# A change to a kernel

A Trainium2 kernel in Tile. Each change is traced through the code before it is run; then its result is given, and at the end why.

## The inputs

From the reference program:

~~~python
D_MODEL = 1024
BATCH = 1
SEQ = 512
DEPTH = 2
D_MIX = D_MODEL
LRU_WIDTH = D_MIX // 2
LRU_BLOCKS = 8
LRU_BLOCK = LRU_WIDTH // LRU_BLOCKS
LRU_CONV = 4
LRU_C = 8.0
RET_HEADS = 4
RET_WIDTH = D_MIX // 4
RET_HEAD_DIM = RET_WIDTH // RET_HEADS
RET_CHUNK = 128
ROPE_BASE = 10000.0
HG_HEADS = 4
HG_WIDTH = D_MIX // 4
HG_HEAD_DIM = HG_WIDTH // HG_HEADS
HG_CHUNK = 64
IN_SPLITS = [LRU_WIDTH, LRU_WIDTH] + [RET_WIDTH] * 4 + [HG_WIDTH] * 4
IN_COLS = sum(IN_SPLITS)
D_FF = ((8 * D_MODEL // 3 + 255) // 256) * 256
FFN_CONV = 3
NORM_EPS = 1e-6
kernel_name = "hymba_style_rglru_retention_hgrn2_convffn"
_drawn_inputs = setup_inputs
def setup_inputs(seed: int = 0) -> dict:
    key = jax.random.key(seed)
    ks = jax.random.split(key, 24)
    f32 = jnp.float32
    nrm = lambda k, shape, s: jax.random.normal(k, shape, f32) * s
    u = jax.random.uniform(ks[9], (DEPTH, LRU_WIDTH), f32, 0.9, 0.999)
    a0 = u ** (1.0 / LRU_C)
    lam = jnp.log(a0) - jnp.log1p(-a0)
    return {
        "x": nrm(ks[0], (BATCH, SEQ, D_MODEL), 1.0),
        "norm1_w": 1.0 + nrm(ks[1], (DEPTH, D_MODEL), 0.02),
        "w_in": nrm(ks[2], (DEPTH, D_MODEL, IN_COLS), D_MODEL ** -0.5),
        "lru_conv_w": nrm(ks[3], (DEPTH, LRU_CONV, LRU_WIDTH), LRU_CONV ** -0.5),
        "lru_conv_b": nrm(ks[4], (DEPTH, LRU_WIDTH), 0.01),
        "lru_wa": nrm(ks[5], (DEPTH, LRU_BLOCKS, LRU_BLOCK, LRU_BLOCK), LRU_BLOCK ** -0.5),
        "lru_ba": nrm(ks[6], (DEPTH, LRU_WIDTH), 0.01),
        "lru_wx": nrm(ks[7], (DEPTH, LRU_BLOCKS, LRU_BLOCK, LRU_BLOCK), LRU_BLOCK ** -0.5),
        "lru_bx": nrm(ks[8], (DEPTH, LRU_WIDTH), 0.01),
        "lru_lambda": lam,
        "ret_norm_w": 1.0 + nrm(ks[10], (DEPTH, RET_WIDTH), 0.02),
        "hg_lower_bounds": nrm(ks[11], (DEPTH, HG_WIDTH), 0.5),
        "hg_norm_w": 1.0 + nrm(ks[12], (DEPTH, HG_WIDTH), 0.02),
        "w_out": nrm(ks[13], (DEPTH, D_MIX, D_MODEL), D_MIX ** -0.5),
        "norm2_w": 1.0 + nrm(ks[14], (DEPTH, D_MODEL), 0.02),
        "ffn_w_up": nrm(ks[15], (DEPTH, D_MODEL, 2 * D_FF), D_MODEL ** -0.5),
        "ffn_conv_w": nrm(ks[16], (DEPTH, FFN_CONV, 2 * D_FF), FFN_CONV ** -0.5),
        "ffn_conv_b": nrm(ks[17], (DEPTH, 2 * D_FF), 0.01),
        "ffn_w_down": nrm(ks[18], (DEPTH, D_FF, D_MODEL), D_FF ** -0.5),
        "final_norm_w": 1.0 + nrm(ks[19], (D_MODEL,), 0.02),
    }
def setup_inputs(seed=0):
    import zlib
    import numpy as np
    out = dict(_drawn_inputs(seed))
    spreads = {}
    factors = {'lru_ba': 64.0,
     'lru_bx': 64.0,
     'ret_norm_w': 6.514,
     'hg_lower_bounds': 2.922,
     'hg_norm_w': 6.799,
     'norm2_w': 2.776,
     'ffn_conv_b': 5.553,
     'final_norm_w': 8.037,
     'lru_conv_b': 4.355}
    for name, (base, spread) in spreads.items():
        noise = np.random.default_rng([zlib.crc32(name.encode()), seed]).standard_normal(out[name].shape)
        drawn = base * np.exp(spread * noise) if base else spread * noise
        out[name] = __import__('jax').numpy.asarray(drawn.astype(out[name].dtype))
    for name, factor in factors.items():
        out[name] = (out[name] * factor).astype(out[name].dtype)
    return out
~~~

## The kernel

This version passes the check below. Parts that the changes do not touch are left out, as marked.

~~~python
from contextlib import ExitStack
import concourse.bass as bass
import concourse.tile as tile
from concourse import mybir
from concourse._compat import with_exitstack
F32 = mybir.dt.float32
F32R = mybir.dt.float32r
U8 = mybir.dt.uint8
I32 = mybir.dt.int32
AF = mybir.ActivationFunctionType
ALU = mybir.AluOpType
PSUM = bass.MemoryType.PSUM
S = 512
D = 1024
DEPTH = 2
KD = D // 128
NC = S // 128
NU = 22
GROUPS = [6, 6, 6, 4]
LEVELS = [1, 2, 4, 8, 16, 32, 64]
EPS = 1e-6
NRAW = 3
NMM = 4
# ... lines 24 to 31 left out
for _n, _w in (
    ("n1", 8), ("n2", 8), ("lcw", 16), ("lcb", 4), ("lba", 4), ("lbx", 4), ("lam", 4),
    ("rnw", 2), ("hnw", 2), ("lb", 2), ("fcw", 132), ("fcb", 44),
):
    PCOLS[_n] = _o
    _o += _w
PL = _o
CCOLS = {}
# ... lines 40 to 46 stand in the diff
CW = _o
MW = CCOLS["mask"][1] + 128
CSMALL = CCOLS["cos"][0]
WCOL = {"lx": 0, "lg": 512, "hg": 2816, "rg": 1792}
# ... lines 51 to 62 stand in the diff
YORDER = [6, 7, 4, 5, 0, 1, 2, 3]
class Flow:
    def __init__(self):
        self.now = 0.0
        self.mark = 0.0
        self.last = None
        self.free = {}
        self.dma = 0.0
        self.chains = []
        self.count = 0
    def spawn(self, gen, delay=0.0):
        self.chains.append([self.now + delay, self.count, None, gen])
        self.count += 1
    def later(self, delay, fn):
# ... lines 77 to 80 left out
        self.spawn(gen(), delay)
    def op(self, eng, cost):
        t = max(self.mark if eng != self.last else self.now, self.free.get(eng, 0.0)) + cost
        if eng == self.last:
            t += 0.12
        self.free[eng] = t
        self.last = eng
        self.mark = max(self.mark, t + HOP)
    def pe(self, cost):
        self.now += cost
        self.mark = max(self.mark, self.now + HOP)
    def load(self, nbytes):
        self.dma = max(self.dma, self.now + 1.6) + nbytes / 358e3
        return self.dma + 0.3
    def step(self):
        while True:
            ready = [c for c in self.chains if c[0] <= self.now and (c[2] is None or c[2]())]
# ... lines 98 to 100 left out
            self.mark, self.last = self.now, None
# ... lines 102 to 106 left out
            if callable(w):
                c[2] = w
                c[0] = self.now
            else:
                c[2] = None
                c[0] = self.mark if w is None else self.now + w
    def advance(self):
        t = [c[0] for c in self.chains if c[0] > self.now]
        assert t, "nothing to wait for"
        self.now = min(t)
    def run(self, main):
        for w in main:
# ... lines 119 to 123 left out
            self.mark, self.last = self.now, None
# ... lines 125 to 128 left out
class Timed:
# ... lines 130 to 132 left out
    def __getattr__(self, op):
        fn = getattr(self.eng, op)
        def call(*args, **kw):
            n = 1
            for d in (args[0] if args else kw["out"]).shape[1:]:
                n *= d
            ptr = any(hasattr(kw.get(a), "shape") for a in ("scale", "bias", "scalar1", "scalar"))
            if self.name == "A":
                c = 0.1 + n * 0.83e-3 + (0.1 if ptr else 0.0)
                t = self.TABLE.get(str(kw["func"]).split(".")[-1])
                if t and t != self.table:
# ... lines 144 to 150 stand in the diff
            return fn(*args, **kw)
        return call
class Slots:
    def __init__(self, n):
        self.n = n
    def free(self):
        return self.n > 0
    def take(self):
        if not self.n:
            yield self.free
        while not self.n:
            yield self.free
        self.n -= 1
    def give(self):
        self.n += 1
@with_exitstack
def kernel_body(ctx, tc, x_in, win, wout, wup, wdn, lruw, params, consts, out):
    nc = tc.nc
    low = ctx.enter_context(tc.tile_pool(name="low", bufs=1, reuse_waits="tile"))
    const = ctx.enter_context(tc.tile_pool(name="const", bufs=1))
    low.tile([128, 2944], F32, name="spare")
    xpool = ctx.enter_context(tc.tile_pool(name="xp", bufs=1))
    xwpool = ctx.enter_context(tc.tile_pool(name="xwp", bufs=1))
    rpool = ctx.enter_context(tc.tile_pool(name="rp", bufs=1))
    rawp = ctx.enter_context(tc.tile_pool(name="raw", bufs=NRAW))
    wp = ctx.enter_context(tc.tile_pool(name="wp", bufs=4))
    mm_ps = ctx.enter_context(tc.tile_pool(name="mm", bufs=NMM, space=PSUM))
    sm_ps = ctx.enter_context(tc.tile_pool(name="sm", bufs=8 - NMM, space=PSUM))
    ctx.enter_context(tc.manual_schedule())
    fl = Flow()
    T = nc.tensor
    V, A, G = Timed(fl, "V", nc.vector), Timed(fl, "A", nc.scalar), Timed(fl, "G", nc.gpsimd)
    mm = Slots(NMM)
    sm = Slots(8 - NMM)
# ... lines 185 to 188 left out
    msk = const.tile([128, len(LEVELS) - 1, 32], U8, name="msk")
    lamc = const.tile([128, DEPTH, 4, 3], F32, name="lamc")
    lbc = const.tile([128, DEPTH, 2, 2], F32, name="lbc")
    const.tile([128, 32], F32, name="pad")
    rpool.tile([128, 32], F32, name="pad")
    hmean = const.tile([128, 128], F32R, name="hmean")
    ones = const.tile([128, 128], F32R, name="ones")
    eps = const.tile([128, 1], F32, name="eps")
    x = [xpool.tile([128, S], F32, name=f"x{k}") for k in range(KD)]
    def cc(name):
# ... lines 199 to 205 stand in the diff
        return prm[:, o:o + n]
    starts = [sum(GROUPS[:i]) for i in range(len(GROUPS))]
    UPS = [[t for u in range(starts[g], starts[g] + GROUPS[g]) for t in (u, u + NU)] for g in range(len(GROUPS))]
    FFN = [("u", 0), ("u", 1), ("d", 0), ("u", 2), ("d", 1), ("u", 3), ("d", 2), ("d", 3)]
    wlist = []
    for l in range(DEPTH):
        wlist += [win[l, i] for i in range(len(WIN))]
        wlist += [wout[l, m] for m in range(KD)]
        for kind, g in FFN:
            if kind == "u":
# ... lines 216 to 224 left out
    def fetch():
        i = pos["raw"]
        if i < NW:
            pos["raw"] += 1
            w = wlist[i].shape[1]
            etas[i] = fl.load(128 * 4 * w)
# ... lines 231 to 236 left out
    def split_w(i):
        if i not in raws:
            yield lambda: i in raws
        if etas[i] > fl.now:
            yield etas[i] - fl.now
        raw = raws.pop(i)
        w = wlist[i].shape[1]
# ... lines 244 to 249 left out
        A.activation(out=wh[:, 0:w], in_=raw[:, 0:w], func=AF.Copy)
        yield None
        V.tensor_tensor(out=wl[:, 0:w], in0=raw[:, 0:w], in1=wh[:, 0:w].bitcast(F32), op=ALU.subtract)
        fetch()
        ready[i] = (wh, wl)
    def next_w(ahead=2):
        i = pos["use"]
        pos["use"] += 1
        while pos["prep"] < NW and pos["prep"] <= i + ahead and (pos["prep"] < HELD or i >= HELD - 2):
            fl.spawn(prep())
            fl.step()
# ... lines 261 to 263 left out
    def mm3(ps, ah, al, bh, bl, start, stop, cost=0.648):
# ... lines 265 to 267 left out
        fl.pe(cost)
    def small(cost, **kw):
        T.matmul(**kw)
        fl.pe(cost)
    def psum(shape, name):
        yield from sm.take()
        return sm_ps.tile(shape, F32, name=name, tag="sm")
    def drop(slots):
        fl.later(fl.mark - fl.now, slots.give)
    def rsqrt_cols(pool, ps, shape, name, bufs=1, out=None):
        v = pool.tile(shape, F32, name=f"{name}_v", bufs=bufs)
        r = pool.tile(shape, F32, name=f"{name}_rc", bufs=bufs)
        t = pool.tile(shape, F32, name=f"{name}_nt", bufs=bufs)
        V.tensor_scalar(out=v, in0=ps, scalar1=EPS, scalar2=None, op0=ALU.add)
        V.tensor_scalar(out=r.bitcast(I32), in0=v.bitcast(I32), scalar1=1, scalar2=None,
                        op0=ALU.logical_shift_right)
        V.tensor_scalar(out=r.bitcast(I32), in0=r.bitcast(I32), scalar1=-1, scalar2=0x5F3759DF,
                        op0=ALU.mult, op1=ALU.add)
        for i in range(3):
            V.tensor_tensor(out=t, in0=r, in1=r, op=ALU.mult)
            V.scalar_tensor_tensor(out=t, in0=t, scalar=-0.5, in1=v, op0=ALU.mult, op1=ALU.mult)
            if i == 2 and out is not None:
                t, r = (a.unsqueeze(len(shape)).to_broadcast(shape + [out.shape[-1]]) for a in (t, r))
# ... lines 291 to 293 left out
    def rsqrt_wide(sq, r, tile_of, weights, name):
        h, lo = tile_of(F32R, 0), tile_of(F32R, 1)
        A.activation(out=h, in_=sq, func=AF.Copy)
        yield None
        V.tensor_tensor(out=lo, in0=sq, in1=h.bitcast(F32), op=ALU.subtract)
        yield None
        ps = yield from psum([128, S], name)
        small(0.216, out=ps, lhsT=weights, rhs=h, start=True, stop=False)
        small(0.216, out=ps, lhsT=weights, rhs=lo, start=False, stop=True)
        yield None
        A.activation(out=r, in_=ps, func=AF.Ln, bias=eps)
        yield None
        A.activation(out=r, in_=r, func=AF.Exp, scale=-0.5)
        yield None
        t = sq
        A.activation(out=t, in_=r, func=AF.Square)
        yield None
        V.scalar_tensor_tensor(out=t, in0=ps, scalar=EPS, in1=t, op0=ALU.add, op1=ALU.mult)
        drop(sm)
        V.scalar_tensor_tensor(out=r, in0=t, scalar=-3.0, in1=r, op0=ALU.add, op1=ALU.mult)
# ... lines 314 to 319 left out
        n.nw, n.h, n.lo, n.sq, n.rb = nw, {}, {}, 0, None
# ... lines 321 to 326 left out
        A.activation(out=h, in_=x[k], func=AF.Copy, scale=n.nw(k))
        yield None
        V.scalar_tensor_tensor(out=lo, in0=x[k], scalar=n.nw(k), in1=h.bitcast(F32),
                               op0=ALU.mult, op1=ALU.subtract)
# ... lines 331 to 333 left out
    def square_x(n, k):
# ... lines 335 to 338 left out
        else:
            sq = rpool.tile([128, S], F32, name="sq", bufs=3)
# ... lines 341 to 350 left out
            yield from rsqrt_wide(n.ssq, v, lambda t, i: rpool.tile([128, S], t, name="sq", bufs=3), ones, "rms_ps")
            n.rb = v
            return
        ps = yield from psum([128, NC], "rms_ps")
# ... lines 355 to 361 left out
        ps = yield from psum([128, S], "rms_rps")
# ... lines 363 to 366 left out
        A.activation(out=rb, in_=ps, func=AF.Copy)
# ... lines 368 to 407 left out
        V.tensor_tensor(out=mx, in0=p0, in1=p1, op=ALU.max)
        ex = tp.tile([128, 2, 2], F32, name="sm_e")
        V.tensor_tensor(out=ex[:, 0, :], in0=p0, in1=mx, op=ALU.subtract)
        V.tensor_tensor(out=ex[:, 1, :], in0=p1, in1=mx, op=ALU.subtract)
        A.activation(out=ex, in_=ex, func=AF.Exp)
        V.tensor_tensor(out=mx, in0=ex[:, 0, :], in1=ex[:, 1, :], op=ALU.add)
        V.reciprocal(out=mx, in_=mx)
        for l in range(DEPTH):
            V.tensor_tensor(out=ex[:, l, :], in0=ex[:, l, :], in1=mx, op=ALU.mult)
        V.tensor_tensor(out=ex[:, 1, :], in0=ex[:, 0, :], in1=ex[:, 1, :], op=ALU.add)
# ... lines 418 to 454 left out
    def mixers(l, n):
        ms = ExitStack()
        mp = ms.enter_context(tc.tile_pool(name=f"mix{l}", bufs=1, reuse_waits="tile"))
        ps_of, evt = {}, set()
        y = {}
        sqs = Slots(2)
        def has(key):
            return lambda: key in evt
        def evac(key):
            yield lambda: key in ps_of and n.rb is not None
            yield from ev.take()
            t = mp.tile([128, S], F32, name="ev", bufs=NEV)
            V.tensor_tensor(out=t, in0=ps_of.pop(key), in1=n.rb, op=ALU.mult)
            drop(mm)
            yield None
            return t
        def evac_v(key):
            yield lambda: key in ps_of and n.rb is not None
            v = mp.tile([128, NC, 256], F32, name="v", bufs=2)
            for b, ps in enumerate(ps_of.pop(key)):
                for i in range(2):
                    c = 2 * b + i
                    A.activation(out=v[:, c, :], in_=ps[:, i, :], func=AF.Copy, scale=n.rc[:, c:c + 1])
                drop(mm)
                yield None
            return v
        hns = Slots(1)
        def head_norm(src, on, key):
            yield from hns.take()
            sq = mp.tile([128, S], F32, name="lr_a", bufs=4)
            v = mp.tile([128, S], F32, name="lr_a", bufs=4)
            def tile_of(t, i):
                return mp.tile([128, S], t, name=("hn_h", "hn_l")[i])
            A.activation(out=sq, in_=src, func=AF.Square)
            yield None
            yield from rsqrt_wide(sq, v, tile_of, hmean, "hn_ps")
            V.scalar_tensor_tensor(out=src, in0=src, scalar=-0.5, in1=v, op0=ALU.mult, op1=ALU.mult)
            drop(hns)
            on[key] = src
            evt.add(("on", key))
        def head_norm_cols(src, on, key):
            yield from sqs.take()
            sq = mp.tile([128, S], F32, name="sq", bufs=2)
            A.activation(out=sq, in_=src, func=AF.Square)
            yield None
            ps = yield from psum([128, NC, 2], "hn_ps")
            for c in range(NC):
                small(0.21, out=ps[:, c, :], lhsT=sq[:, c * 128:(c + 1) * 128], rhs=hm2)
            drop(sqs)
            yield None
            hx = low.tile([128, NC, 2, 64], F32, name="hc_x")
            rsqrt_cols(mp, ps, [128, NC, 2], "hc", bufs=2, out=hx)
            drop(sm)
            yield None
            ps = yield from psum([128, S], "hn_rps")
            for c in range(NC):
                small(0.22, out=ps[:, c * 128:(c + 1) * 128],
                      lhsT=hx[:, c].rearrange("p h n -> p (h n)"), rhs=ident)
            yield None
            V.tensor_tensor(out=src, in0=src, in1=ps, op=ALU.mult)
            drop(sm)
            on[key] = src
            evt.add(("on", key))
        def split_y(src, k):
            i = YORDER.index(k)
            yield has(("xfree", i))
            h = xwpool.tile([128, S], F32R, name=f"xh{i}")
            lo = xwpool.tile([128, S], F32R, name=f"xl{i}")
            A.activation(out=h, in_=src, func=AF.Copy)
# ... lines 524 to 527 left out
        def gated(key, on, okey, nw, k):
            g = yield from evac(key)
            yield from sqs.take()
            sg = mp.tile([128, S], F32, name="sq", bufs=2)
            A.activation(out=sg, in_=g, func=AF.Sigmoid)
            yield None
            G.tensor_tensor(out=g, in0=g, in1=sg, op=ALU.mult)
            drop(sqs)
            yield None
            yield has(("on", okey))
            V.scalar_tensor_tensor(out=on[okey], in0=on[okey], scalar=nw, in1=g, op0=ALU.mult, op1=ALU.mult)
            drop(ev)
            yield None
            yield from split_y(on[okey], k)
        def key_rows(src, fill):
            ps = yield from psum([128, NC - 1, 128], "k_tps")
            for c in range(NC - 1):
                T.transpose(ps[:, c, :], src[:, c * 128:(c + 1) * 128], ident)
                fl.pe(0.11)
            yield None
            kr = mp.tile([128, NC - 1, 128], F32, name="k_rows", bufs=2)
            fill(kr, ps)
# ... lines 550 to 556 stand in the diff
            yield None
            sv = low.tile([128, NC - 1, 128], F32, name="r_sv")
            V.scalar_tensor_tensor(out=sv, in0=ps, scalar=64.0,
                                   in1=hmean.bitcast(F32).unsqueeze(1).to_broadcast([128, NC - 1, 128]),
                                   op0=ALU.mult, op1=ALU.mult)
            for c in range(1, NC - 1):
                V.scalar_tensor_tensor(out=sv[:, c, :], in0=sv[:, c - 1, :], scalar=dec(c), in1=sv[:, c, :],
                                       op0=ALU.mult, op1=ALU.add)
# ... lines 565 to 598 stand in the diff
                    d0 = (2 * ft + h) * 64
                    small(0.13, out=ops[64 * h:64 * h + 64, cs], lhsT=v[:, c, d0:d0 + 64], rhs=sc(c, h),
                          start=False, stop=False, skip_group_check=True)
# ... lines 602 to 721 stand in the diff
                V.scalar_tensor_tensor(out=xc[:, d:], in0=xr[:, :S - d], scalar=pc(l, "lcw", (3 - d) * 4 + j),
                                       in1=xc[:, d:], op0=ALU.mult, op1=ALU.add)
            drop(ev)
            yield None
            xcs[j] = xc
            evt.add(("xc", j))
        def lru_batch():
            js = range(4)
            gts, av = {}, {}
            for j in js:
                yield has(("xc", j))
                pss = []
                for w in range(2):
                    pss.append((yield from psum([128, S], "lr_ps")))
                for w in range(2):
                    small(0.857, out=pss[w], lhsT=lw[:, w, j, :], rhs=xcs[j])
                yield None
                gts[j] = []
                for w, bn in ((0, "lba"), (1, "lbx")):
                    g = mp.tile([128, S], F32, name=f"lr_g{w}", bufs=4)
                    A.activation(out=g, in_=pss[w], func=AF.Sigmoid, bias=pc(l, bn, j))
                    drop(sm)
                    gts[j].append(g)
                G.tensor_tensor(out=gts[j][1], in0=gts[j][1], in1=xcs[j], op=ALU.mult)
            yield None
            yield has(("on", ("h", 0)))
            yield has(("on", ("h", 1)))
            for j in js:
                r = gts[j][0]
                a = mp.tile([128, S], F32, name="lr_a", bufs=4)
                A.activation(out=a, in_=r, func=AF.Exp, scale=lamc[:, l, j, 0:1])
                A.activation(out=xcs[j], in_=r, func=AF.Exp, scale=lamc[:, l, j, 1:2])
# ... lines 754 to 756 left out
            for j in js:
                V.scalar_tensor_tensor(out=xcs[j], in0=xcs[j], scalar=1.0, in1=gts[j][0], op0=ALU.add, op1=ALU.mult)
            yield None
            for j in js:
                A.activation(out=xcs[j], in_=xcs[j], func=AF.Sqrt)
                evt.add(("sqrt", j))
            yield None
            def scan(j):
                V.tensor_tensor(out=xcs[j], in0=xcs[j], in1=gts[j][1], op=ALU.mult)
                yield None
                V.tensor_tensor_scan(out=gts[j][1], data0=av[j], data1=xcs[j], initial=0.0, op0=ALU.mult, op1=ALU.add)
                hst[j] = gts[j][1]
                evt.add(("h", j))
            for j in js:
                fl.spawn(scan(j))
        def lru_gate(j):
            yield has(("sqrt", 3))
            g = yield from evac(("lg", j))
            A.activation(out=g, in_=g, func=AF.Gelu_apprx_tanh)
            yield None
            yield has(("h", j))
            V.tensor_tensor(out=hst[j], in0=hst[j], in1=g, op=ALU.mult)
# ... lines 779 to 793 stand in the diff
            G.tensor_tensor(out=sw, in0=sw, in1=cc("sin"), op=ALU.mult)
            yield None
            V.tensor_tensor(out=r, in0=r, in1=sw, op=ALU.add)
            yield None
            rot[kind, ft] = r
            evt.add((kind, ft))
        def ret_values():
            vv["r"] = yield from evac_v("rv")
            evt.add("rv")
        def ret_chain(ft):
            if ft:
                yield has(("rt_done", ft - 1))
            yield has(("rq", ft))
# ... lines 807 to 813 stand in the diff
            for c in range(NC):
                cs = slice(c * 128, (c + 1) * 128)
                for h in range(2):
                    hs = slice(64 * h, 64 * h + 64)
                    small(0.15, out=pss[h][:, c, :], lhsT=rk[hs, cs], rhs=rq[hs, cs])
            yield None
            for h in range(2):
                hd = 2 * ft + h
                V.scalar_tensor_tensor(out=st[:, h], in0=pss[h], scalar=kin[:, hd:hd + 1],
                                       in1=tri.unsqueeze(1).to_broadcast([128, NC, 128]), op0=ALU.mult, op1=ALU.mult)
                drop(sm)
            def fill(kr, ps):
                for h in range(2):
                    hs = slice(64 * h, 64 * h + 64)
                    A.activation(out=kr[:, :, hs], in_=ps[:, :, hs], func=AF.Copy,
# ... lines 829 to 835 stand in the diff
                            in1=gtab[ft].unsqueeze(1).to_broadcast([128, NC, 128]), op=ALU.mult)
            drop(sm)
            evt.add(("rt_done", ft))
            yield None
# ... lines 840 to 846 stand in the diff
            fl.spawn(lru_gate(j))
        fl.spawn(lru_batch())
        def ropes():
            for ft in range(2):
                for kind in ("rq", "rk"):
                    yield from rope(kind, ft)
        fl.spawn(ropes())
        fl.spawn(ret_values())
        for ft in range(2):
            fl.spawn(ret_chain(ft))
        for ft in range(2):
            fl.spawn(gated(("hg", ft), hon, ("h", ft), pc(l, "hnw", ft), 6 + ft))
        for ft in range(2):
            fl.spawn(gated(("rg", ft), ron, ("r", ft), pc(l, "rnw", ft), 4 + ft))
        def put(key):
            def done(i, ps):
                ps_of[key[i]] = ps
            return done
        i = 0
        while i < len(WNAMES):
            if WIN[i][0] == "v":
                banks = []
                ws = []
                for b in range(2):
                    yield from mm.take()
                    banks.append(mm_ps.tile([128, 2, 256], F32, name="vps", tag="mm"))
                for hf in range(2):
                    wh, wl = yield from next_w()
                    for c in range(NC):
                        ts = slice(c * 128, (c + 1) * 128)
                        for k in range(4):
                            sl = slice(k * 256, (k + 1) * 256)
                            kk = 4 * hf + k
                            mm3(banks[c // 2][:, c % 2, :], n.h[kk][:, ts], n.lo[kk][:, ts], wh[:, sl], wl[:, sl],
                                hf == 0 and k == 0 and c % 2 == 0, hf == 1 and k == 3 and c % 2 == 1, cost=0.327)
# ... lines 882 to 884 left out
            else:
# ... lines 886 to 888 left out
                yield from matmul_tiles(n, j - i, put(WNAMES[i:j]), first=i == 0, joint=i == l == 0,
                                        freed=(lambda k: evt.add(("xfree", k))) if j == len(WIN) else None)
# ... lines 891 to 894 left out
        def add_x(m, ps):
            V.tensor_tensor(out=x[m], in0=x[m], in1=ps, op=ALU.add)
            drop(mm)
# ... lines 898 to 900 left out
        while m < KD:
            pair = 2 if m == 0 else 1
            got = []
            for p in range(pair):
                w = yield from next_w()
                yield from mm.take()
                got.append((w, mm_ps.tile([128, S], F32, name="ops", tag="mm")))
            cut = KD - 2 if pair == 2 else KD
            for js in (range(cut), range(cut, KD)):
                for p in range(pair):
                    (wh, wl), ps = got[p]
                    for j in js:
# ... lines 913 to 915 left out
                        sl = slice(k * 128, (k + 1) * 128)
# ... lines 917 to 922 left out
            for p in range(pair):
                fl.spawn(add_x(m + p, got[p][1]), 0.2)
            m += pair
        return n2, fs
    def ffn(l, n, nxt):
# ... lines 928 to 931 left out
        def post(t, ps):
# ... lines 933 to 935 left out
            yield from hsl.take()
            hs = fp.tile([128, S], F32, name="hs", bufs=3)
            V.scalar_tensor_tensor(out=hs, in0=ps, scalar=-0.5, in1=n.rb, op0=ALU.mult, op1=ALU.mult)
# ... lines 939 to 967 left out
        def up(gi):
            ts = UPS[gi]
# ... lines 970 to 982 left out
                ps = mm_ps.tile([128, S], F32, name="dps", tag="mm")
# ... lines 984 to 991 left out
        def down_and_norm(gi):
            cnt = GROUPS[gi]
            H = S // 2
# ... lines 995 to 1000 left out
            def add_half(m, ps, ts, sps, hf):
# ... lines 1002 to 1004 left out
                if m == 0:
                    sq = acc[hf] = rpool.tile([128, S], F32, name="ssq")[:, :H]
                else:
                    sq = fp.tile([128, H], F32, name="cg")
# ... lines 1009 to 1064 left out
            for hf in range(2):
                ts = slice(hf * H, hf * H + H)
# ... lines 1067 to 1073 left out
                    ps = mm_ps.tile([128, H], F32, name="dps", tag="mm")
# ... lines 1075 to 1083 left out
        for kind, g in FFN:
# ... lines 1085 to 1091 left out
    def main():
# ... lines 1093 to 1120 left out
        def begin():
# ... lines 1122 to 1146 left out
            for k in range(KD):
# ... lines 1148 to 1150 left out
                else:
                    last = square_x(n, k)
                    next(last)
                    next(last)
            fl.free.update(A=17.5, V=18.0)
            fl.now = 4.2
            fl.spawn(last, 13.8)
            yield 15.5
            mskf = rpool.tile([128, MW], F32, name="sq", bufs=3)
            nc.sync.dma_start(out=mskf, in_=consts[:, CW - MW:CW])
            fl.load(128 * MW * 4)
# ... lines 1162 to 1164 left out
            V.tensor_copy(out=hmean, in_=mskf[:, 0:128])
            V.tensor_copy(out=ones, in_=dmean.to_broadcast([128, 128]))
            V.tensor_copy(out=msk.rearrange("p i r -> p (i r)"), in_=mskf[:, 128:])
# ... lines 1168 to 1170 left out
        fl.spawn(begin())
# ... lines 1172 to 1179 left out
    fl.run(main())
def _layout(inputs):
    import numpy as np
    a = {k: np.asarray(v) for k, v in inputs.items()}
    def cols(v):
        return v.reshape(-1, 128).T
    def tiles(w):
        k, c = w.shape[0] // 128, w.shape[1] // 128
# ... lines 1188 to 1190 left out
    for l in range(DEPTH):
        w = a["w_in"][l]
        ts = []
        for e in WIN:
            if e[0] == "f":
                ts.append(tiles(w[:, e[1]:e[1] + 128])[0])
            else:
                h = w[512 * e[2]:512 * e[2] + 512, e[1]:e[1] + 256]
                ts.append(h.reshape(4, 128, 256).transpose(1, 0, 2).reshape(128, 1024))
        if l == 0:
            t = np.stack(ts[:2]).reshape(2, 128, 2, 2, 256).transpose(2, 1, 3, 0, 4)
            ts[:2] = t.reshape(2, 128, 1024)
        win.append(np.stack(ts))
    win = np.stack(win)
    wout = np.stack([tiles(a["w_out"][l]) for l in range(DEPTH)])
    wup = np.stack([tiles(a["ffn_w_up"][l]) for l in range(DEPTH)])
    wdn = []
    for l in range(DEPTH):
# ... lines 1209 to 1212 left out
        wdn.append(np.concatenate(parts, axis=1))
    wdn = np.stack(wdn)
    lruw = np.zeros((DEPTH, 128, 2, 4, 128), a["lru_wa"].dtype)
    for i, nm in enumerate(("lru_wa", "lru_wx")):
# ... lines 1217 to 1219 left out
    ps = []
# ... lines 1221 to 1227 left out
    ps.append(cols(a["final_norm_w"]))
    params = np.concatenate(ps, axis=1)
    return [x, win, wout, wup, wdn, lruw, params] + _constants()
def _constants():
    import numpy as np
    f = np.float32
    c = np.zeros((128, CW), f)
    def put(name, v):
        o, w = CCOLS[name]
# ... lines 1237 to 1242 stand in the diff
    put("kout", np.exp(lg[None, :] * (128 - i[:, None])) * 0.125)
    put("g128", np.exp(lg[2 * np.arange(2)[None, :] + i[:, None] // 64] * 128))
    hi = (i[:, None] // 64 == np.arange(2)[None, :])
    put("hind", hi)
    put("hmean", (i[:, None] // 64 == i[None, :] // 64) / 64.0)
    put("hm2", hi / 64.0)
    put("dmean", 1.0 / D)
    inv = f(10000.0) ** (-np.arange(0, 64, 2, dtype=f) / f(64))
    ang = (np.arange(S, dtype=f)[:, None] * inv[None, :]).astype(f).astype(np.float64)
    put("cos", np.cos(ang).T[i % 32])
    put("sin", np.sin(ang).T[i % 32] * np.where(i % 64 < 32, -1.0, 1.0)[:, None])
    for ft in range(2):
        put(f"G{ft}", np.exp(lg[2 * ft + i // 64][:, None] * i[None, :]))
    m = np.zeros((128, len(LEVELS) - 1, 32), f)
    r = np.arange(32)
    for j, s in enumerate(LEVELS[:-1]):
        b = (r // s) * 2 * s
        m[:, j, :] = (i[:, None] % 64 >= b[None, :]) & (i[:, None] % 64 < b[None, :] + s)
    put("mask", m.reshape(128, -1))
    return [c]
_NAMES = ["x", "win", "wout", "wup", "wdn", "lruw", "params", "consts"]
def kernel(**inputs):
    import numpy as np
# ... lines 1266 to 1269 left out
    for name, v in zip(_NAMES, _layout(inputs)):
        v = np.ascontiguousarray(v)
        arrays[f"in_{name}_dram"] = v
        args.append(nc.dram_tensor(f"in_{name}_dram", v.shape, mybir.dt.from_np(v.dtype), kind="ExternalInput").ap())
    args.append(nc.dram_tensor("out_0_dram", (128, 2, KD, S // 2), F32, kind="ExternalOutput").ap())
# ... lines 1275 to 1278 left out
    return np.ascontiguousarray(o.transpose(2, 0, 1, 3).reshape(D, S).T).reshape(1, S, D)
~~~

## The check

Each version is built for the chip and then run in the instruction-level simulator with its race detector on. The run must end, and the outputs must be finite and agree with the reference within bounds. A version can fail by a data race, a semaphore race, a deadlock, NaN or inf, wrong values, a read of memory that it has not written, or a refusal by the build. The simulator fills memory that was never written with NaN and refuses most reads of bytes that still belong to an earlier tile. Tile gives a tile its slot at its first write; tiles of one tag take their slots in the order in which the code first writes them, while other ready work may be reordered; a deadlock over slots is found when the kernel is built. The race detector takes semaphore waits and drains, with what follows from them, as order. Queue order serves between TensorE's matmuls and transposes, except in the row-tile case below; on another engine it does not order a compute instruction's write after an earlier compute instruction's read, whatever the distance. It also counts as data races, when nothing orders them, two engines on one PSUM bank and 32-partition quadrant, reads included; two matmuls from different row tiles of one tiling mode into one bank and quadrant; and two Pool instructions in which different Q7 cores both read or both write the same 16 partitions, the cores being counted from each operand's start partition. A wait on an engine's compute instruction covers its earlier compute instructions. Most reads of SBUF or PSUM bytes last written under another tensor's name are refused, padding included.

## Change 1, to the kernel above

~~~diff
--- before.py
+++ after.py
@@ -40,7 +40,7 @@
 _o = 0
 for _n, _w in (
     ("ident", 128), ("tri", 128), ("kin", 4), ("kout", 4), ("g128", 2), ("hind", 2), ("hm2", 2), ("dmean", 1),
-    ("G0", 128), ("G1", 128), ("cos", S), ("sin", S), ("hmean", 128), ("mask", 192),
+    ("G0", 128), ("G1", 128), ("id64", 64), ("cos", S), ("sin", S), ("hmean", 128), ("mask", 192),
 ):
     CCOLS[_n] = (_o, _w)
     _o += _w
@@ -51,12 +51,12 @@
 TAIL = "lx0 lx1 lx2 lx3 hg0 hg1 rg0 rg1 lg0 lg1 lg2 lg3".split()
 TAIL = [(t[:2], int(t[2])) for t in TAIL]
 WIN = (
-    [("f", 2304), ("f", 2048), ("v", 2560, 0), ("v", 2560, 1), ("f", 2432), ("f", 2176)]
+    [("f", 2304), ("f", 2048), ("f", 2432), ("f", 2176), ("v", 2560, 0), ("v", 2560, 1)]
     + [("f", 1024), ("f", 1280), ("v", 1536, 0), ("v", 1536, 1), ("f", 1152), ("f", 1408)]
     + [("f", WCOL[n] + 128 * j) for n, j in TAIL]
 )
 WNAMES = (
-    [("hf", 0), ("hq", 0), "hv", None, ("hf", 1), ("hq", 1)]
+    [("hf", 0), ("hq", 0), ("hf", 1), ("hq", 1), "hv", None]
     + [("rq", 0), ("rk", 0), "rv", None, ("rq", 1), ("rk", 1)]
     + TAIL
 )
@@ -144,7 +144,7 @@
                     self.table = t
                     c += 1.29
             elif self.name == "V":
-                c = 0.07 + n * (0.52e-3 if op in ("tensor_copy", "tensor_scalar") else 1.04e-3) + (0.06 if ptr else 0.0)
+                c = 0.07 + n * (1.65e-3 if op == "copy_predicated" else 0.52e-3 if op in ("tensor_copy", "tensor_scalar") else 1.04e-3) + (0.06 if ptr else 0.0)
             else:
                 c = 0.15 + n * (0.8e-3 if op == "memset" else 2.1e-3)
             self.flow.op(self.name, c)
@@ -199,7 +199,7 @@
         o, w = CCOLS[name]
         return csm[:, o:o + w] if o < CSMALL else cbig[:, o - CSMALL:o - CSMALL + w]
     ident, tri, kin, kout, g128 = cc("ident"), cc("tri"), cc("kin"), cc("kout"), cc("g128")
-    hind, hm2, dmean = cc("hind"), cc("hm2"), cc("dmean")
+    hind, hm2, dmean, id64 = cc("hind"), cc("hm2"), cc("dmean"), cc("id64")
     gtab = [cc("G0"), cc("G1")]
     def pc(l, name, j=0, n=1):
         o = l * PL + PCOLS[name] + j
@@ -550,7 +550,7 @@
             drop(sm)
             yield None
             return kr
-        def states_both(kr, v, ft, dec):
+        def states(kr, v, ft, dec):
             ps = yield from psum([128, NC - 1, 128], "k_mps")
             for c in range(NC - 1):
                 small(0.22, out=ps[:, c, :], lhsT=kr[:, c, :], rhs=v[:, c, 128 * ft:128 * ft + 128])
@@ -565,34 +565,12 @@
             drop(sm)
             yield None
             return sv
-        def states(kr, v, ft, dec):
-            ps = yield from psum([128, NC - 1, 64], "k_mps")
-            for c in range(NC - 1):
-                for h in range(2):
-                    hs = slice(64 * h, 64 * h + 64)
-                    d0 = (2 * ft + h) * 64
-                    small(0.06, out=ps[hs, c, :], lhsT=kr[:, c, hs], rhs=v[:, c, d0:d0 + 64], skip_group_check=True)
-            yield None
-            sv = mp.tile([128, NC - 1, 64], F32, name="k_sv", bufs=2)
-            V.tensor_copy(out=sv[:, 0, :], in_=ps[:, 0, :])
-            for c in range(1, NC - 1):
-                V.scalar_tensor_tensor(out=sv[:, c, :], in0=sv[:, c - 1, :], scalar=dec(c), in1=ps[:, c, :],
-                                       op0=ALU.mult, op1=ALU.add)
-            drop(sm)
-            yield None
-            return sv
         def mix_values(ft, v, sc, sv, q):
             ops = yield from psum([128, S], "k_o")
-            both = sv.shape[2] == 128
             for c in range(1, NC):
                 cs = slice(c * 128, (c + 1) * 128)
-                if both:
-                    small(0.22, out=ops[:, cs], lhsT=sv[:, c - 1, :], rhs=q[:, cs],
-                          start=c == 1, stop=False, skip_group_check=True)
-                else:
-                    for h in range(2):
-                        small(0.13, out=ops[64 * h:64 * h + 64, cs], lhsT=sv[:, c - 1, :], rhs=q[:, h, cs],
-                              start=c == 1, stop=False, skip_group_check=True)
+                small(0.22, out=ops[:, cs], lhsT=sv[:, c - 1, :], rhs=q[:, cs],
+                      start=c == 1, stop=False, skip_group_check=True)
             for c in range(NC):
                 cs = slice(c * 128, (c + 1) * 128)
                 for h in range(2):
@@ -602,120 +580,170 @@
             yield None
             return ops
         hon, ron = {}, {}
-        hfk, vv = {}, {}
+        vv = {}
+        qa = mp.tile([128, 2, 2 * S], F32, name="qp")
+        fa = mp.tile([128, 2 * S], F32, name="f")
+        ka = mp.tile([128, 2 * S], F32, name="k")
+        sta = mp.tile([128, 4 * NC, 128], F32, name="st")
+        NB = 2 * NC
         def hg_forget(ft):
             fp = yield from evac(("hf", ft))
-            f = mp.tile([128, S], F32, name="f", bufs=2)
-            kt = mp.tile([128, S], F32, name="k", bufs=2)
+            f, kt = fa[:, ft * S:ft * S + S], ka[:, ft * S:ft * S + S]
             lb, olb = lbc[:, l, ft, 0:1], lbc[:, l, ft, 1:2]
             A.activation(out=f, in_=fp, func=AF.Sigmoid)
             A.activation(out=kt, in_=fp, func=AF.Sigmoid, scale=-1.0)
             drop(ev)
             yield None
             V.tensor_scalar(out=f, in0=f, scalar1=olb, scalar2=lb, op0=ALU.mult, op1=ALU.add)
-            yield None
             V.tensor_scalar(out=kt, in0=kt, scalar1=olb, scalar2=None, op0=ALU.mult)
             yield None
-            hfk[ft] = (f, kt)
             evt.add(("hfk", ft))
         def hg_values():
             vv["h"] = yield from evac_v("hv")
             evt.add("hv")
-        def hg_chain(ft):
-            qp = mp.tile([128, 2, S], F32, name="qp", bufs=2)
-            G.memset(qp, 0.0)
+        def hg_query(ft):
+            ts = slice(ft * S, ft * S + S)
+            if ft == 0:
+                for h in range(2):
+                    G.memset(qa[64 - 64 * h:128 - 64 * h, h, :], 0.0)
             q = yield from evac(("hq", ft))
             yield from sqs.take()
             sg = mp.tile([128, S], F32, name="sq", bufs=2)
             A.activation(out=sg, in_=q, func=AF.Sigmoid)
             yield None
             V.tensor_tensor(out=q, in0=q, in1=sg, op=ALU.mult)
-            drop(sqs)
             yield has(("hfk", ft))
-            f, kt = hfk[ft]
-            yield None
-            yield from sqs.take()
-            qk = mp.tile([128, S], F32, name="sq", bufs=2)
-            G.tensor_tensor(out=qk, in0=q, in1=kt, op=ALU.mult)
+            yield None
+            qk = sg
+            V.tensor_tensor(out=qk, in0=q, in1=ka[:, ts], op=ALU.mult)
+            V.tensor_tensor(out=q, in0=q, in1=fa[:, ts], op=ALU.mult)
+            yield None
             for h in range(2):
                 hs = slice(64 * h, 64 * h + 64)
-                V.tensor_tensor(out=qp[hs, h, :], in0=q[hs, :], in1=f[hs, :], op=ALU.mult)
+                A.activation(out=qa[hs, h, ts], in_=q[hs, :], func=AF.Copy)
             drop(ev)
-            yield None
-            st = mp.tile([128, NC * 2, 128], F32, name="st", bufs=2)
-            def diag():
-                dps = yield from psum([128, NC, 2], "hg_dps")
-                for c in range(NC):
-                    small(0.21, out=dps[:, c, :], lhsT=qk[:, c * 128:(c + 1) * 128], rhs=hind)
-                drop(sqs)
+            dps = yield from psum([128, NC, 2], "hg_dps")
+            for c in range(NC):
+                small(0.21, out=dps[:, c, :], lhsT=qk[:, c * 128:(c + 1) * 128], rhs=hind)
+            drop(sqs)
+            yield None
+            V.tensor_tensor(out=sta[:, ft * NB:ft * NB + NB, 0:64],
+                            in0=dps.rearrange("p c h -> p (c h)").unsqueeze(2).to_broadcast([128, NB, 64]),
+                            in1=id64.unsqueeze(1).to_broadcast([128, NB, 64]), op=ALU.mult)
+            drop(sm)
+            yield None
+            evt.add(("hq", ft))
+        def hg_chain():
+            for ft in range(2):
+                yield has(("hq", ft))
+            p = fa
+            for i, s in enumerate(LEVELS):
+                if s == 64:
+                    pl = yield from psum([128, NC, 2, 64], "hg_pl")
+                else:
+                    pl = yield from psum([128, NB, 2, 32], "hg_pl")
+                for c in range(NB):
+                    for b in range(1 if s == 64 else 2):
+                        m = 64 * (c % 2) if s == 64 else 64 * b
+                        q0 = c * 128 + 64 * b
+                        n = 128 if s == 64 else 64
+                        rhs = qa[:, :, q0:q0 + n].rearrange("p h (b t s) -> p h b t s", t=2, s=s)[:, :, :, 1, :]
+                        small(0.1 if s == 64 else 0.05,
+                              out=pl[m:m + 64, c // 2 if s == 64 else c].rearrange("p h (b s) -> p h b s", s=s),
+                              lhsT=ka[:, q0:q0 + 64], rhs=rhs, skip_group_check=True)
                 yield None
-                V.tensor_tensor(out=st,
-                                in0=dps.rearrange("p c h -> p (c h)").unsqueeze(2).to_broadcast([128, NC * 2, 128]),
-                                in1=ident.unsqueeze(1).to_broadcast([128, NC * 2, 128]), op=ALU.mult)
-                drop(sm)
-                evt.add(("diag", ft))
-            yield from diag()
-            p = f
-            for i, s in enumerate(LEVELS):
-                pl = yield from psum([128, NC, 2, 64 if s == 64 else 32], "hg_pl")
-                for c in range(NC):
-                    for b in range(1 if s == 64 else 2):
-                        m = 64 * b
-                        q0 = c * 128 + m
-                        n = 128 if s == 64 else 64
-                        rhs = qp[:, :, q0:q0 + n].rearrange("p h (b t s) -> p h b t s", t=2, s=s)[:, :, :, 1, :]
-                        small(0.22 if s == 64 else 0.083, out=pl[m:m + 64, c].rearrange("p h (b s) -> p h b s", s=s),
-                              lhsT=kt[:, q0:q0 + 64], rhs=rhs, skip_group_check=True)
-                yield None
-                nb2 = S // (2 * s)
+                nb2 = S // s
                 pv = p[:, 0:2 * nb2].rearrange("p (b t) -> p b t", t=2)
-                kl = kt.rearrange("p (b t s) -> p b t s", t=2, s=s)[:, :, 0, :]
-                G.tensor_tensor(out=kl, in0=kl, in1=pv[:, :, 1:2].to_broadcast([128, nb2, s]), op=ALU.mult)
-                go = fl.mark
-                fl.mark, fl.last = fl.now, None
-                qr = qp.rearrange("p h (b t s) -> p h b t s", t=2, s=s)[:, :, :, 1, :]
+                kl = ka.rearrange("p (b t s) -> p b t s", t=2, s=s)[:, :, 0, :]
+                V.tensor_tensor(out=kl, in0=kl, in1=pv[:, :, 1:2].to_broadcast([128, nb2, s]), op=ALU.mult)
+                qr = qa.rearrange("p h (b t s) -> p h b t s", t=2, s=s)[:, :, :, 1, :]
                 V.tensor_tensor(out=qr, in0=qr,
                                 in1=pv[:, :, 0].unsqueeze(1).unsqueeze(3).to_broadcast([128, 2, nb2, s]), op=ALU.mult)
-                go = max(go, fl.mark)
-                p2 = mp.tile([128, S // 2], F32, name=f"hg_p{ft}", bufs=2)
+                go = fl.mark
+                p2 = mp.tile([128, S], F32, name="hg_p", bufs=2)
                 V.tensor_tensor(out=p2[:, 0:nb2], in0=pv[:, :, 0], in1=pv[:, :, 1], op=ALU.mult)
                 if s == 64:
-                    A.activation(out=st[0:64, :, 64:128], in_=pl[0:64].rearrange("p c h t -> p (c h) t"), func=AF.Copy)
+                    for m in range(2):
+                        A.activation(out=sta[0:64].rearrange("p (c m h) q -> p c m h q", m=2, h=2)[:, :, m, :, 64:128],
+                                     in_=pl[64 * m:64 * m + 64], func=AF.Copy)
+                elif s == 32:
+                    for m in (0, 64):
+                        A.activation(out=sta[m:m + 32, :, 32:64], in_=pl[m:m + 32].rearrange("p c h q -> p (c h) q"),
+                                     func=AF.Copy)
                 else:
-                    for m in (0, 64):
-                        V.copy_predicated(
-                            out=st[m:m + 64, :, m:m + 64].rearrange("p g (b t s) -> p g b t s", t=2, s=s)[:, :, :, 1, :],
-                            mask=msk[m:m + 64, i, :].rearrange("p (b s) -> p b s", s=s).unsqueeze(1).to_broadcast(
-                                [64, NC * 2, 32 // s, s]),
-                            data=pl[m:m + 64].rearrange("p c h (b s) -> p (c h) b s", s=s),
-                        )
+                    V.copy_predicated(
+                        out=sta[:, :, 0:64].rearrange("p g (b t s) -> p g b t s", t=2, s=s)[:, :, :, 1, :],
+                        mask=msk[:, i, :].rearrange("p (b s) -> p b s", s=s).unsqueeze(1).to_broadcast(
+                            [128, 2 * NB, 32 // s, s]),
+                        data=pl.rearrange("p c h (b s) -> p (c h) b s", s=s),
+                    )
                 drop(sm)
                 p = p2
                 if s == 1:
-                    evt.add(("f_free", ft))
+                    evt.add("f_free")
                 yield go - fl.now
             def fill(kr, ps):
                 A.activation(out=kr, in_=ps, func=AF.Copy)
-            kr = yield from key_rows(kt, fill)
+            krs = []
+            for ft in range(2):
+                krs.append((yield from key_rows(ka[:, ft * S:ft * S + S], fill)))
             yield has("hv")
-            sv = yield from states(kr, vv["h"], ft, lambda c: p[:, c:c + 1])
-            ops = yield from mix_values(ft, vv["h"], lambda c, h: st[:, 2 * c + h, :], sv, qp)
-            o = mp.tile([128, S], F32, name="hg_on", bufs=2)
-            A.activation(out=o, in_=ops, func=AF.Copy)
+            v = vv["h"]
+            ps = yield from psum([128, 2, NC - 1, 64], "k_mps")
+            for ft in range(2):
+                for c in range(NC - 1):
+                    for h in range(2):
+                        hs = slice(64 * h, 64 * h + 64)
+                        d0 = (2 * ft + h) * 64
+                        small(0.06, out=ps[hs, ft, c, :], lhsT=krs[ft][:, c, hs], rhs=v[:, c, d0:d0 + 64],
+                              skip_group_check=True)
+            yield None
+            sv = mp.tile([128, 2, NC - 1, 64], F32, name="k_sv")
+            V.tensor_copy(out=sv[:, :, 0, :], in_=ps[:, :, 0, :])
+            for ft in range(2):
+                for c in range(1, NC - 1):
+                    V.scalar_tensor_tensor(out=sv[:, ft, c, :], in0=sv[:, ft, c - 1, :],
+                                           scalar=p[:, ft * NC + c:ft * NC + c + 1], in1=ps[:, ft, c, :],
+                                           op0=ALU.mult, op1=ALU.add)
             drop(sm)
-            evt.add(("hg_done", ft))
-            yield None
-            yield from head_norm(o, hon, ("h", ft))
+            yield None
+            pss = []
+            for ft in range(2):
+                pss.append((yield from psum([128, S], "k_o")))
+            for ft in range(2):
+                ops = pss[ft]
+                for b in range(2):
+                    bs = slice(64 * b, 64 * b + 64)
+                    for c in range(NC):
+                        for h in range(2):
+                            d0 = (2 * ft + h) * 64
+                            small(0.1, out=ops[64 * h:64 * h + 64, c * 128 + 64 * b:(c + 1) * 128],
+                                  lhsT=v[bs, c, d0:d0 + 64], rhs=sta[bs, ft * NB + 2 * c + h, 0:128 - 64 * b],
+                                  start=b == c == 0, stop=False, skip_group_check=True)
+                for c in range(1, NC):
+                    for h in range(2):
+                        hs = slice(64 * h, 64 * h + 64)
+                        small(0.11, out=ops[hs, c * 128:(c + 1) * 128], lhsT=sv[hs, ft, c - 1, :],
+                              rhs=qa[hs, h, ft * S + c * 128:ft * S + (c + 1) * 128],
+                              start=False, stop=False, skip_group_check=True)
+            yield None
+            for ft in range(2):
+                o = mp.tile([128, S], F32, name="hg_on", bufs=2)
+                A.activation(out=o, in_=pss[ft], func=AF.Copy)
+                drop(sm)
+                evt.add(("hg_done", ft))
+                fl.spawn(head_norm(o, hon, ("h", ft)))
+            yield None
         lw = mp.tile([128, 2, 4, 128], F32, name="lw")
         nc.sync.dma_start(out=lw, in_=lruw[l])
-        xc2, xcs, hst = {}, {}, {}
+        xc4, xcs, hst = [], {}, {}
         def lru_conv(j):
             yield has(("hg_done", 0))
             yield has(("hg_done", 1))
             xr = yield from evac(("lx", j))
-            if j // 2 not in xc2:
-                xc2[j // 2] = mp.tile([128, 2, S], F32, name="qp", bufs=2)
-            xc = xc2[j // 2][:, j % 2, :]
+            if not xc4:
+                xc4.append(mp.tile([128, 4, S], F32, name="qp"))
+            xc = xc4[0][:, j, :]
             A.activation(out=xc, in_=xr, func=AF.Identity, scale=pc(l, "lcw", 3 * 4 + j), bias=pc(l, "lcb", j))
             yield None
             for d in (1, 2, 3):
@@ -779,15 +807,17 @@
             drop(ev)
             yield None
             yield from split_y(hst[j], j)
-        rot = {}
+        rot, rots, rst = {}, {}, []
         def rope(kind, ft):
             a = yield from evac((kind, ft))
-            yield has(("hg_done", 1) if ft else ("f_free", 1))
+            yield has(("hg_done", 1) if ft else "f_free")
             sw = mp.tile([128, S], F32, name="sw")
             for b in range(4):
                 src = (b ^ 1) * 32
                 nc.scalar.dma_start(out=sw[b * 32:(b + 1) * 32, :], in_=a[src:src + 32, :])
-            r = mp.tile([128, S], F32, name="k" if ft else "f", bufs=2)
+            if ft not in rots:
+                rots[ft] = mp.tile([128, 2, S], F32, name="fk"[ft])
+            r = rots[ft][:, kind == "rk", :]
             V.tensor_tensor(out=r, in0=a, in1=cc("cos"), op=ALU.mult)
             drop(ev)
             yield 5.0
@@ -807,7 +837,9 @@
             yield has(("rk", ft))
             rq, rk = rot["rq", ft], rot["rk", ft]
             yield has(("hg_done", ft))
-            st = mp.tile([128, 2, NC, 128], F32, name="st", bufs=2)
+            if not rst:
+                rst.append(mp.tile([128, 2, 2, NC, 128], F32, name="st"))
+            st = rst[0][:, ft]
             pss = []
             for h in range(2):
                 pss.append((yield from psum([128, NC, 128], "rt_ps")))
@@ -829,7 +861,7 @@
                                  scale=kout[:, 2 * ft + h:2 * ft + h + 1])
             kr = yield from key_rows(rk, fill)
             yield has("rv")
-            sv = yield from states_both(kr, vv["r"], ft, lambda c: g128[:, ft:ft + 1])
+            sv = yield from states(kr, vv["r"], ft, lambda c: g128[:, ft:ft + 1])
             ops = yield from mix_values(ft, vv["r"], lambda c, h: st[:, h, c, :], sv, rq)
             o = mp.tile([128, S], F32, name="rt_on", bufs=2)
             V.tensor_tensor(out=o.rearrange("p (c n) -> p c n", c=NC), in0=ops.rearrange("p (c n) -> p c n", c=NC),
@@ -840,7 +872,8 @@
             yield from head_norm_cols(o, ron, ("r", ft))
         for ft in range(2):
             fl.spawn(hg_forget(ft))
-            fl.spawn(hg_chain(ft))
+            fl.spawn(hg_query(ft))
+        fl.spawn(hg_chain())
         fl.spawn(hg_values())
         for j in range(4):
             fl.spawn(lru_conv(j))
@@ -1237,6 +1270,7 @@
         c[:, o:o + w] = v
     i = np.arange(128)
     put("ident", np.eye(128))
+    put("id64", i[:, None] % 64 == np.arange(64)[None, :])
     put("tri", (i[:, None] <= i[None, :]))
     lg = np.log1p(-np.exp2(-5.0 - np.arange(4)))
     put("kin", np.exp(-lg[None, :] * i[:, None]) * 0.125)
~~~

### Trace

1. Hunks in order.
- `CCOLS`, `_constants`, `cc`: new `id64`, 64 columns before `cos`, so it lies in `csm`.
- `WIN`/`WNAMES`: the two `hv` halves move behind `hf1`, `hq1`.
- `Timed`: a cost for `copy_predicated`, used only by the issue model.
- `states_both` renamed `states`; the old `states` and the `else` arm of `mix_values` are removed.
- New shared tiles with one slot each: `qa` (tag `qp`, [128,2,1024]), `fa` (`f`), `ka` (`k`), `sta` (`st`, [128,16,128]).
- `hg_query(ft)`: memsets, `qk = sg` in place, copies into `qa`, diagonal into `sta[..., 0:64]`.
- `hg_chain()`: both `ft` in one pass; `pl` [128,8,2,32] or [128,4,2,64]; `hg_p` [128,512]; `k_sv`; new output matmuls into `pss[ft]`.
- `lru_conv`, `rope`, `ret_chain`: one later tile each under `qp`, `f`, `k`, `st`.
- Spawn list.

2. Weights. `WIN` and `WNAMES` permute alike: 2304 `hf0`, 2048 `hq0`, 2432 `hf1`, 2176 `hq1`, then `hv`. Entries 0 and 1 stay, so the `ts[:2]` interleave for layer 0 is intact. The grouping lines 886 to 888 are left out. Four `f` entries come in a row and `NMM = 4`. Each bank returns through `drop(mm)` in `evac`, which needs no later weight.

3. Sizes. `qp` was 2 × 4096 B and is 8192 B. `f` and `k` were 2 × 2048 and are 4096. `st` was 2 × 4096 and is 8192. `hg_p` was two tags × 2 × 1024 and is 2 × 2048. `k_sv` was 2 × 768 and is 1536. The later tiles [128,4,512], [128,2,512] and [128,2,2,4,128] are 8192, 4096 and 8192 B, so they fit their tags. Only `id64` adds 256 B. For PSUM, `pl` is 8·2·32·4 = 2048 B, or 4·2·64·4 = 2048 B, and `k_mps` is 1536 B: one bank each.

4. Who writes `qa`? For h=0 the memset covers partitions 64:128 and for h=1 partitions 0:64, over all 1024 columns. The copies `qa[hs, h, ts]` fill the other halves for both `ft`, and `hg_chain` waits on both `("hq", ft)`. Every byte is written.
The two Pool memsets are neighbours. Counted from each start partition, both use cores 0 to 3, but they write partitions 64:128 and 0:64, which are disjoint. The rule on the same 16 partitions is not met.

5. Who writes `sta`? The diagonal fills columns 0:64 on all partitions and all 16 groups. Level 64 fills `sta[0:64][..., 64:128]`, with group = 4c+2m+h for chunk 2c+m, which matches `pl[64m:, c//2]`. The reads are `sta[0:64, g, 0:128]` for b=0 and `sta[64:128, g, 0:64]` for b=1. Partitions 64:128 × columns 64:128 are never written and never read.
At level 32, `sta[m:m+32, :, 32:64]` equals the old mask row (`i%64 < 32`). The level-64 copy with m=1 reads PSUM from partition 64 into SBUF partition 0 on ScalarE. The Trainium skill does not say whether the builder accepts that shift, so nothing rests on it.

6. Level loop. With s=1, `nb2 = 512`, `pv = fa[:, 0:1024]` and `p2[:, 0:512]`. With s=8, `nb2 = 64` reads 128 columns, which level 4 wrote. With s=64, `nb2 = 8` leaves `p[:, 0:8]`, indexed `ft*4 + c` for c = 1, 2, giving 1, 2, 5, 6.
The `pl` matmuls take `lhsT=ka[:, q0:q0+64]` on all 128 partitions, so they share one row tile. They have default start and stop and accumulate nothing. The `k_mps` matmuls also contract over 128 partitions. In `copy_predicated`, `sta` and `msk` both start at partition 0.

7. Readers of `pl`. Levels below 32 have VectorE alone, and levels 32 and 64 have ScalarE alone, so no two readers share a bank.

8. Output matmuls: which rows of the array? The removed arm used `lhsT=sv[:, c-1, :]` and the kept loop `lhsT=v[:, c, d0:d0+64]`, both K=128. The new ones slice the partitions:
- b=0: `lhsT=v[0:64, c, ...]`, K=64, M=64, row tile 0, out `ops[64h:64h+64, c*128:(c+1)*128]`.
- b=1: `lhsT=v[64:128, c, ...]`, K=64, M=64, row tile 64, out `ops[64h:64h+64, c*128+64:(c+1)*128]`.

The Trainium skill, "TensorE: Matmul & The Clock Gate", states that the tile's row comes from the start partition of `lhsT` and `rhs`, and its column from the output's start partition. So b=0 and b=1 are two row tiles of one 64×64 mode.

9. Run for ft=0. b=0 issues (c0,h0), (c0,h1), … (c3,h0), (c3,h1), and b=1 follows at once with (c0,h0), (c0,h1). `ops` is [128,512] fp32, one bank.
- (b0,c3,h1) writes quadrants 2 and 3, columns 384:512, from row tile 0.
- Two instructions later, (b1,c0,h1) writes quadrants 2 and 3 of the same bank, columns 64:128, from row tile 64.
- For h=0, (b0,c3,h0) and (b1,c0,h0) do the same on quadrants 0 and 1.
- (b1,c0,h) also accumulates on bytes that (b0,c0,h) wrote.

Does anything order them? No yield, drain or other engine's work stands between the b loops. The operands `v` and `sta` were finished before b=0 began, so any wait on them covers no matmul of b=0. Both halves write one tile, and only TensorE queue order remains, which the check does not accept across row tiles.
The Trainium skill, "PSUM — Partial Sum Buffer", states that different row tiles may not use one bank at the same time, that software must synchronise them, and that disjoint columns do not help. This is a race on every schedule.

10. The state matmuls repeat it. For h=0, `lhsT=sv[0:64, ft, c-1, :]` is row tile 0 into quadrants 0 and 1, directly after (b1,c3,h0) from row tile 64. For h=1 the row tile is 64, as for b=1.

11. Flags. `start=b == c == 0` is set for h=0 and h=1, on different quadrant pairs. (b0,c≥1) finds clear bits and overwrites, then b=1 and the state terms add. The sums are right apart from the race.

12. Slot hand-over. `rots[0]` under `f` is issued after `f_free`, and `fa` is last read at level 1. `rots[1]`, `xc4` and `rst` are issued after `hg_done`, which follows all reads of `ka`, `qa` and `sta`. The two `k_rows` slots are both read by the `k_mps` matmuls before `ret_chain` asks for one. `hg_query` holds one `sqs` slot and drops it after `dps`. The printed lines show no cycle.

13. Weighing. Shapes, space and first writes close, and no refusal or deadlock follows from the printed lines. The unordered row-tile writes into `pss[0]` in layer 0 (steps 9 and 10) are certain and come before any output. The forecast is a data race on that PSUM bank.

Verdict before the run: it fails with a data race (chance of passing: 10 in 100).

### Result

The version failed with a data race.

~~~text
PsumBankConflict: PSUM bank conflict (core 0): PE WRITE(k_o_1076) and the earlier PE WRITE(k_o_1076) both use PSUM bank 6, partitions 0-31, and nothing orders them: the earlier instruction is PE instruction #559 and engine PE is only synchronized with PE instructions through #522. PSUM collision: two Tensor Engine matmuls from different row tiles (stationary operands at SBUF partitions 0 and 64, tiling mode 64x64) write the same PSUM bank quadrant (partitions 0-63 and 0-63) without ordering. The PE array runs different row tiles of one tiling mode concurrently; on trn2 this is NRT error 1004 (PSUM_COLLISION) at 4 or more fp32 columns per matmul and silently wrong sums at 1-2 columns.
Prior Instruction I-1084 :  PE Matmult out=[dt.float32@k_o_1076_set+384:[[512, 64], [1, 128]]] in=[dt.float32@st_224_set+768:[[2048, 64], [1, 128]], dt.float32@v_559_set+768:[[1024, 64], [1, 64]]] start_tensor_calc=False stop_tensor_calc=False tile_size=(64, 64) tile_position=(0, 0) 
Current Instruction I-1086 :  PE Matmult out=[dt.float32@k_o_1076_set+64:[[512, 64], [1, 64]]] in=[dt.float32@st_224_set+131072:[[2048, 64], [1, 64]], dt.float32@v_559_set+65536:[[1024, 64], [1, 64]]] start_tensor_calc=False stop_tensor_calc=False tile_size=(64, 64) tile_position=(64, 0) 
~~~

## Trying a fix

Steps 9 and 10 found it: I-1084 is (b0,c3,h0), row tile 0, and I-1086 is (b1,c0,h0), row tile 64, both in `k_o_1076`; PE is synchronized only through #522, before #559. Each row tile needs its own bank, state terms included, and a sum outside PSUM.

~~~diff
--- before.py
+++ after.py
@@ -708,9 +708,9 @@
             drop(sm)
             yield None
-            pss = []
+            outs = []
             for ft in range(2):
-                pss.append((yield from psum([128, S], "k_o")))
-            for ft in range(2):
-                ops = pss[ft]
+                pss = []
+                for b in range(2):
+                    pss.append((yield from psum([128, S], "k_o")))
                 for b in range(2):
                     bs = slice(64 * b, 64 * b + 64)
@@ -718,20 +718,28 @@
                         for h in range(2):
                             d0 = (2 * ft + h) * 64
-                            small(0.1, out=ops[64 * h:64 * h + 64, c * 128 + 64 * b:(c + 1) * 128],
+                            small(0.1, out=pss[b][64 * h:64 * h + 64, c * 128 + 64 * b:(c + 1) * 128],
                                   lhsT=v[bs, c, d0:d0 + 64], rhs=sta[bs, ft * NB + 2 * c + h, 0:128 - 64 * b],
-                                  start=b == c == 0, stop=False, skip_group_check=True)
+                                  start=c == 0, stop=False, skip_group_check=True)
                 for c in range(1, NC):
                     for h in range(2):
                         hs = slice(64 * h, 64 * h + 64)
-                        small(0.11, out=ops[hs, c * 128:(c + 1) * 128], lhsT=sv[hs, ft, c - 1, :],
+                        small(0.11, out=pss[h][hs, c * 128:(c + 1) * 128], lhsT=sv[hs, ft, c - 1, :],
                               rhs=qa[hs, h, ft * S + c * 128:ft * S + (c + 1) * 128],
                               start=False, stop=False, skip_group_check=True)
-            yield None
+                yield None
+                o = mp.tile([128, S], F32, name="hg_on", bufs=2)
+                A.activation(out=o, in_=pss[0], func=AF.Copy)
+                drop(sm)
+                ov = o.rearrange("p (c t n) -> p c t n", t=2, n=64)
+                bv = pss[1].rearrange("p (c t n) -> p c t n", t=2, n=64)
+                V.tensor_tensor(out=ov[:, :, 1, :], in0=ov[:, :, 1, :], in1=bv[:, :, 1, :], op=ALU.add)
+                V.tensor_tensor(out=ov[64:128, 1:NC, 0, :], in0=ov[64:128, 1:NC, 0, :],
+                                in1=bv[64:128, 1:NC, 0, :], op=ALU.add)
+                drop(sm)
+                yield None
+                outs.append(o)
             for ft in range(2):
-                o = mp.tile([128, S], F32, name="hg_on", bufs=2)
-                A.activation(out=o, in_=pss[ft], func=AF.Copy)
-                drop(sm)
                 evt.add(("hg_done", ft))
-                fl.spawn(head_norm(o, hon, ("h", ft)))
+                fl.spawn(head_norm(outs[ft], hon, ("h", ft)))
             yield None
         lw = mp.tile([128, 2, 4, 128], F32, name="lw")
~~~

Bank `pss[0]` now sees only row tile 0 and `pss[1]` only row tile 64. The adds read exactly what `pss[1]` received: odd half-blocks everywhere, and even ones of chunks 1 to 3 on partitions 64:128. Two slots are held at a time, as before, and `hg_done` still follows both passes. Risks: state matmuls of h=1 meet set and clear bits in one instruction, and the partition-shifting ScalarE copy at level 64 is untested. A pass is likely. Chance of passing: 77 in 100.

The patched version passed the check.

The run confirms the cure: `pss[b]` and `pss[h]` keep row tiles 0 and 64 in separate banks, with no wait added between the two row tiles; the patched version was not run on a chip. "Each row tile needs its own bank" is too strict, since ordering the row tiles would also do. The patch gives up summing in one PSUM bank: two VectorE adds per `ft`. The level-64 copy and the mixed written bits passed.

## Why change 1 failed

The deciding rule is in the check: matmuls from different row tiles of one tiling mode into one bank and quadrant need an order beyond TensorE queue order, even on disjoint columns. These matmuls write 64 or 128 columns, so by the message this is error 1004 on trn2 (not run). Before the change, the output loops contracted over 128 partitions, and the kept `lhsT=rk[hs, cs]` matmuls have one bank per `h`, `pss[h]`.

The trace in hindsight. Step 9 decided it and listed the reported pair. Step 10 is false in "directly after (b1,c3,h0)": (b1,c3,h1) stands between, so the state matmul comes two instructions later. That second conflict was not reached. Step 2 rested on left-out grouping lines. The patched version keeps step 5's ScalarE copy from partition 64 to 0 and step 4's two `qa` memsets, and the check accepted both; chip behaviour is not run.

To carry over. When a change slices `lhsT` and `rhs` so that matmuls start at different partitions, such as 0 and 64, list each matmul's row tile, PSUM bank and quadrants. Writes from two row tiles of one tiling mode into one bank and quadrant are not ordered by TensorE queue order, even on disjoint columns; they need a cure such as separate banks, or a wait or an explicit drain between them.
